# A change to a kernel

A Trainium2 kernel in raw Bass. Each change is traced through the code before it is run; then its result is given, and at the end why.

## The inputs

From the reference program:

~~~python
D_MODEL = 1024
BATCH = 1
SEQ = 256
DEPTH = 2
GRID_W = 64
CTX_LEN = 256
H_M = 4
DH_M = 128
M_W = H_M * DH_M
H_A = 8
H_KV = 2
DH_A = 64
A_Q = H_A * DH_A
A_KV = H_KV * DH_A
GQA_GROUP = H_A // H_KV
WINDOW = 128
WIN_BLOCK = 128
ROPE_THETA = 10000.0
AB_WIDTHS = (M_W, M_W, M_W, M_W, 4 * H_M, A_Q, A_KV, A_KV)
MIX_W = M_W + A_Q
H_C = 4
DK_C = 128
DV_C = 256
C_K = H_C * DK_C
C_V = H_C * DV_C
GATE_RANK = 16
GATE_TAU = 16.0
C_WIDTHS = (C_K, C_K, C_V, C_V, 2 * GATE_RANK)
CHUNK = 64
N_KEYS = 128
N_EXPERTS = N_KEYS * N_KEYS
PEER_HEADS = 8
PEER_TOPK = 16
PEER_KEY_DIM = 256
PEER_HALF = PEER_KEY_DIM // 2
PEER_CHUNK = 128
N_EVEN = (DEPTH + 1) // 2
N_ODD = DEPTH // 2
DEEPNORM_ALPHA = (2 * DEPTH) ** 0.25
DEEPNORM_BETA = (8 * DEPTH) ** -0.25
LN_EPS = 1e-5
DEPTH_2 = 1
EPS = 1e-6
CONV_WIDTH = 4
N_BRANCHES = 3
GMLP_WIDTH = D_MODEL
GMLP_GROUPS = 8
GMLP_GROUP_DIM = GMLP_WIDTH // GMLP_GROUPS
GMLP_CHUNK = 128
LRU_WIDTH = D_MODEL
LRU_HEADS = 8
LRU_C = 8.0
def setup_inputs(seed=0):
    out = dict(first_inputs(seed))
    for name, value in second_inputs(seed + 1).items():
        if name != "x":
            out[name + "_2"] = value
    return out
def setup_inputs(seed=0):
    import zlib
    import numpy as np
    out = dict(_drawn_inputs(seed))
    spreads = {}
    factors = {'b_mod': 4.77,
     'ab_norm_w': 8.0,
     'ab_sink': 8.0,
     'gla_gate_up': 3.091,
     'gla_norm_w': 8.0,
     'peer_wq': 5.851,
     'peer_keys': 5.783,
     'peer_u': 6.449,
     'peer_v': 5.739,
     'lru_b_r_2': 8.0,
     'lru_b_i_2': 7.497,
     'gmlp_ln_g_2': 2.722,
     'gmlp_ln_b_2': 3.053}
    for name, (base, spread) in spreads.items():
        noise = np.random.default_rng([zlib.crc32(name.encode()), seed]).standard_normal(out[name].shape)
        drawn = base * np.exp(spread * noise) if base else spread * noise
        out[name] = __import__('jax').numpy.asarray(drawn.astype(out[name].dtype))
    for name, factor in factors.items():
        out[name] = (out[name] * factor).astype(out[name].dtype)
    return out
~~~

## The kernel

This version passes the check below. Parts that the changes do not touch are left out, as marked.

~~~python
import math
from contextlib import ExitStack, contextmanager
import numpy as np
import concourse.bass as bass
from concourse import mybir
from concourse.alu_op_type import AluOpType as ALU
F32 = mybir.dt.float32
U32 = mybir.dt.uint32
ACT = mybir.ActivationFunctionType
AX_X = mybir.AxisListType.X
P = 128
D = 1024
KC = D // P
SEQ = 256
CTX = 256
TOK = CTX + SEQ
TT = TOK // P
BANK = 512
DEPTH = 2
# ... lines 20 to 26 left out
class Stage:
    def __init__(self, nc, name, ctx):
        self.nc, self.name, self.ctx, self.sems = nc, name, ctx, []
    def sem(self, name):
        s = self.ctx.enter_context(self.nc.semaphore(f"{self.name}_{name}"))
        self.sems.append(s)
        return s
    def sb(self, name, shape, dt=F32):
        return self.ctx.enter_context(self.nc.sbuf_tensor(f"{self.name}_{name}", shape, dt))
    def ps(self, name, shape, dt=F32):
        return self.ctx.enter_context(self.nc.psum_tensor(f"{self.name}_{name}", shape, dt))
# ... lines 38 to 40 left out
        st = Stage(nc, name, ctx)
# ... lines 42 to 45 left out
class Link:
    def __init__(self, eng, sem, base=0):
        self.eng, self.sem, self.n = eng, sem, base
    def __call__(self, ins):
        self.n = self.n + 1
        ins.then_inc(self.sem, 1)
        self.eng.wait_ge(self.sem, self.n)
class Weights:
    def __init__(self, nc, ctx, plan):
        self.slots = ctx.enter_context(nc.sbuf_tensor("weight_slots", [P, 2, KC, BANK], F32))
        self.loaded = [ctx.enter_context(nc.semaphore(f"weights_loaded{s}")) for s in range(2)]
        self.plan = plan
        self.at = 0
        self.n = 0
    def tiles(self, entry):
        _, w, n_cols, kb = entry
        rows = w.rearrange("(b k p) n -> b p k n", p=P, k=KC)
        return [(rows[b], n0, min(BANK, n_cols - n0)) for n0 in range(0, n_cols, BANK) for b in range(kb)]
    def ahead(self, i):
        at = self.at
# ... lines 66 to 72 left out
    def load(self, sp, i, n0=None):
        tile = self.ahead(i)
        if tile is None:
            return
        rows, first, width = tile
        slot = (self.n + i) % 2
        sp.dma_start(self.slots[:, slot, :, 0:width], rows[:, :, ds(first if n0 is None else n0, width)]).then_inc(self.loaded[slot], 16)
# ... lines 80 to 84 left out
    def count(self, i, turn):
        before = (self.n + 1 - (self.n + i) % 2) // 2
        return 16 * before + 16 * turn + 16
def stage_linear(nc, name, weights, act_t, tiles, out, feature=False, func=None, side=None, rows=None):
    planned, w, n_cols, kb = weights.plan[weights.at]
# ... lines 90 to 110 left out
    both = func is None and len(groups(BANK)) > 1 and side is None
    with stage(nc, name) as st:
# ... lines 113 to 121 left out
        def multiply(pe, i, width, turn, half, b, t):
            slot = (weights.n + i) % 2 if isinstance(i, int) else (weights.n + half) % 2
            pe.wait_ge(weights.loaded[slot], weights.count(i if isinstance(i, int) else half, turn))
# ... lines 125 to 142 left out
        def empty(eng, mine, n_steps, n0, width, half, dve, tile):
            eng.wait_ge(mm_done, n_steps + 2)
            todo = [x for x in groups(width) if not both or x[3] % 2 == (1 if dve else 0)]
            for i, (g, rows, cols, bank, col) in enumerate(todo):
                src = acc[0:rows, half, bank, col:col + cols]
                if by_tile:
                    f = ds(tile * (BANK // P) + g, 1)
                    dst, src = flat[:, :, f, :].rearrange("p m o t -> p m (o t)"), src.rearrange("p (m t) -> p m t", t=P)
                else:
                    dst = flat[0:rows, where(n0, g, cols)]
                if dve:
                    ins = nc.vector.tensor_copy(dst, src)
                else:
                    ins = nc.scalar.activation(dst, src, func or ACT.Copy)
                if i == len(todo) - 1:
                    ins.then_inc(mine, 1)
            if not todo:
                eng.sem_inc(mine, 1)
        pairs = full // 2 if kb == 1 and full >= 4 and not side else 0
# ... lines 162 to 169 left out
        with nc.Block() as block:
            @block.sync
            def _(sp):
# ... lines 173 to 178 left out
                if looped:
                    with sp.Fori(0, looped) as i:
                        for s in range(2):
                            sp.wait_ge(mm_done, i * 2 + (s + 3))
                            weights.load(sp, s + 2, i * (2 * BANK) + (s + 2) * BANK)
                for i in range(2 * looped, steps):
                    sp.wait_ge(mm_done, i + 3)
                    weights.load(sp, i + 2)
                if rows:
                    sp.wait_ge(rows_loaded, 16 * len(rows.pairs))
                    rows.there = True
            @block.tensor
            def _(pe):
                pe.sem_inc(mm_done, 2)
                def one(t, n0, width, half, turn):
                    for b in range(kb):
                        i = t * kb + b
                        multiply(pe, i, width, i // 2 if isinstance(i, int) else turn, half, b, t)
                run(pe, one)
                for at in range(steps * len(groups(BANK)), len(parts)):
                    do("tensor", pe, at)
            @block.scalar
            def _(act):
                act.sem_inc(act_out, 2)
                def one(t, n0, width, half, turn):
                    per = kb * len(groups(BANK))
                    if side:
                        for at in range(t * per, (t + 1) * per):
                            do("scalar", act, at)
                    empty(act, act_out, t * kb + kb, n0, width, half, False, t)
                run(act, one)
                for at in range(steps * len(groups(BANK)), len(parts)):
                    do("scalar", act, at)
            @block.vector
            def _(dve):
                dve.sem_inc(dve_out, 2)
                if both:
                    run(dve, lambda t, n0, width, half, turn: empty(dve, dve_out, t * kb + kb, n0, width, half, True, t))
                for at in range(len(parts)):
# ... lines 218 to 244 stand in the diff
                    link = Link(dve, chain)
                    for i in range(len(tiles)):
                        make(link, i).then_inc(made, 1)
# ... lines 248 to 254 stand in the diff
                    for k in range(per):
                        c = per * q + k
                        last = nc.tensor.transpose(ps[:, i % 4, k, :], src[:, tiles[m], c * P:(c + 1) * P], ident)
# ... lines 258 to 266 stand in the diff
def turn_parts(nc, st, ident, src, dst, tiles, chunks, banks=2, ready=None, per_part=2):
    per = min(4, chunks)
    turned, emptied = st.sem("turn_done"), st.sem("turn_emptied")
    ps = st.ps("turn", [P, banks, 4, P])
    quads = [(m, q) for m in range(len(tiles)) for q in range(chunks // per)]
    def part(lo, hi):
        def tensor(pe):
            if lo == 0 and ready:
                ready(pe)
            for i in range(lo, hi):
                m, q = quads[i]
                if i >= banks:
                    pe.wait_ge(emptied, i - banks + 1)
                for k in range(per):
                    c = per * q + k
                    last = nc.tensor.transpose(ps[:, i % banks, k, :], src[:, tiles[m], c * P:(c + 1) * P], ident)
                last.then_inc(turned, 1)
        def scalar(act):
            for i in range(lo, hi):
                m, q = quads[i]
                act.wait_ge(turned, i + 1)
                nc.scalar.activation(dst[:, per * q:per * q + per, m * P:(m + 1) * P], ps[:, i % banks, 0:per, :], ACT.Copy).then_inc(emptied, 1)
        return {"tensor": tensor, "scalar": scalar}
    parts = [part(lo, min(lo + per_part, len(quads))) for lo in range(0, len(quads), per_part)]
    return parts, emptied, len(quads)
class Modulation:
    def __init__(self, nc, st, weights, name, silu_c, bias, mod_rows, first, banks):
        planned, _, n, _ = weights.plan[weights.at]
        assert planned == name, (planned, name)
        self.nc, self.weights, self.silu_c, self.banks = nc, weights, silu_c, banks
        self.tiles = n // BANK
        self.bias, self.mod_rows, self.first = bias, mod_rows, first
        self.bias_sb = st.sb("mod_bias", [2, 2, BANK])
        self.rows = st.sb("mod_rows", [2, 2, BANK])
        self.used, self.taken = st.sem("mod_used"), st.sem("mod_taken")
        self.bias_loaded = [st.sem(f"mod_bias_loaded{s}") for s in range(2)]
# ... lines 303 to 307 left out
    def tensor(self, pe, u, units):
        for step in self.share(u, units):
            i, k = divmod(step, KC)
            slot = (self.weights.n + i) % 2
            if k == 0:
                pe.wait_ge(self.weights.loaded[slot], self.weights.count(i, i // 2))
                if i >= len(self.banks):
                    pe.wait_ge(self.taken, i - len(self.banks) + 1)
            ins = self.nc.tensor.matmul(self.banks[i % len(self.banks)][0:2, :], self.silu_c[:, k, :], self.weights.slots[:, slot, k, :],
                                        start=(k == 0), stop=(k == KC - 1))
            if k == KC - 1:
                ins.then_inc(self.used, 1)
    def vector(self, dve, u, units):
        for step in self.share(u, units):
# ... lines 322 to 325 left out
            dve.wait_ge(self.used, i + 1)
            dve.wait_ge(self.bias_loaded[s], 16 * turn + 16)
            if turn:
                dve.wait_ge(self.stored[s], 16 * turn)
            ins = self.nc.vector.tensor_tensor(self.rows[:, s, :], self.banks[i % len(self.banks)][0:2, :], self.bias_sb[:, s, :], ALU.add)
            if (self.first + i * BANK) // D in (1, 4):
                ins.then_inc(self.link_sem, 1)
                self.links = self.links + 1
                dve.wait_ge(self.link_sem, self.links)
                ins = self.nc.vector.tensor_scalar(self.rows[:, s, :], self.rows[:, s, :], 1.0, None, ALU.add)
            ins.then_inc(self.taken, 1)
    def sync(self, sp):
        def bias(i):
            at = self.first + i * BANK
            if i < self.tiles:
                sp.dma_start(self.bias_sb[:, i % 2, :], self.bias[at:at + BANK].partition_broadcast(2)).then_inc(self.bias_loaded[i % 2], 16)
        bias(0)
        bias(1)
        for i in range(self.tiles):
            sp.wait_ge(self.used, i + 1)
            self.weights.load(sp, i + 2)
            sp.wait_ge(self.taken, i + 1)
            at = self.first + i * BANK
            sp.dma_start(self.mod_rows[:, at:at + BANK], self.rows[:, i % 2, :]).then_inc(self.stored[i % 2], 16)
            bias(i + 2)
        for s in range(2):
            sp.wait_ge(self.stored[s], 16 * ((self.tiles + 1 - s) // 2))
    def done(self):
        self.weights.n += self.tiles
        self.weights.at += 1
def stage_conditions(nc, weights, c, c_ctx, silu_c):
    with stage(nc, "conditions") as st:
        cols = st.sb("cols", [P, KC, 2])
        loaded = st.sem("loaded")
        with nc.Block() as block:
            @block.sync
            def _(sp):
                sp.dma_start(cols[:, :, 0], c.rearrange("a (k p) -> p (a k)", p=P), allow_slow_non_contiguous=True).then_inc(loaded, 16)
                sp.dma_start(cols[:, :, 1], c_ctx.rearrange("(k p) -> p k", p=P), allow_slow_non_contiguous=True).then_inc(loaded, 16)
                weights.begin(sp)
            @block.scalar
# ... lines 367 to 391 stand in the diff
        self.buffer = sb(f"{name}_rows", [P, len(sources), D])
        self.pairs = [(self.buffer[:, i, :], src.partition_broadcast(P)) for i, src in enumerate(sources)]
        n = len(gates)
        self.norm_rows = n + 2
        self.gate = {m: self.buffer[:, i, :] for i, (ms, _) in enumerate(gates) for m in ms}
        self.weight, self.bias = self.buffer[:, n, :], self.buffer[:, n + 1, :]
        self.mod = {m: (self.buffer[:, n + 2 + 2 * i, :], self.buffer[:, n + 3 + 2 * i, :]) for i, (ms, _, _) in enumerate(mods) for m in ms}
        self.there = False
    def load(self, eng, sem, mod_sem=None):
        for i, (dst, src) in enumerate(self.pairs):
            eng.dma_start(dst, src).then_inc(mod_sem if mod_sem is not None and i >= self.norm_rows else sem, 16)
def stage_residual_norm(nc, name, x, y, tiles, rows, weights=None, turn=None, keys=None, loads=()):
    with stage(nc, name) as st:
        loaded, chain, var_ready, std_ready = st.sem("loaded"), st.sem("chain"), st.sem("var_ready"), st.sem("std_ready")
        keys_loaded, made, turned, emptied = st.sem("keys_loaded"), st.sem("made"), st.sem("turned"), st.sem("emptied")
        stats = st.sb("stats", [P, 2, 6])
        agg = st.sb("agg", [P, 4, 2])
        std = st.sb("std", [P, 4])
        rstd = st.sb("rstd", [P, 4])
        ps = st.ps("turned", [P, 4, 4, P])
        mods_loaded = st.sem("mods_loaded")
        quads = []
        if keys:
            for q in range(HALVES // 4):
                quads.append((0, [keys[1][:, c, :] for c in range(4 * q, 4 * q + 4)], keys[2][:, 4 * q:4 * q + 4, :]))
        if turn:
            ident, h, h_t = turn
            for i in range(len(tiles)):
                for q in range(KC // 4):
                    quads.append((i + 1, [h[:, i, c * P:(c + 1) * P] for c in range(4 * q, 4 * q + 4)], h_t[:, 4 * q:4 * q + 4, i * P:(i + 1) * P]))
        with nc.Block() as block:
            @block.sync
            def _(sp):
                if not rows.there:
                    rows.load(sp, loaded, mods_loaded)
                if keys:
                    sp.dma_start(keys[1], keys[0]).then_inc(keys_loaded, 16)
                if weights:
                    weights.begin(sp)
                for dst, src, there in loads:
                    sp.dma_start(dst, src).then_inc(there, 16)
            @block.vector
            def _(dve):
# ... lines 435 to 437 left out
                def sums(i):
# ... lines 439 to 441 left out
                    nc.vector.bn_stats(stats[:, 0, :], x[:, m, 0:BANK]).then_inc(chain, 1)
# ... lines 443 to 445 left out
                    nc.vector.tensor_scalar(agg[:, i, 1:2], agg[:, i, 1:2], LN_EPS, None, ALU.add).then_inc(var_ready, 1)
                def normalise(i):
# ... lines 448 to 453 left out
                    if turn:
                        scale, shift = rows.mod[m]
                        if not rows.there:
                            dve.wait_ge(mods_loaded, 16 * (len(rows.pairs) - rows.norm_rows))
                        link(nc.vector.tensor_tensor(h[:, i, :], x[:, m, :], scale, ALU.mult))
                        nc.vector.tensor_tensor(h[:, i, :], h[:, i, :], shift, ALU.add).then_inc(made, 1)
# ... lines 460 to 464 left out
            if quads:
                @block.tensor
                def _(pe):
                    if keys:
                        pe.wait_ge(keys_loaded, 16)
                    for i, (tile, blocks, _) in enumerate(quads):
                        if tile:
                            pe.wait_ge(made, tile)
                        if i >= 4:
                            pe.wait_ge(emptied, i - 3)
                        for k, src in enumerate(blocks):
                            last = nc.tensor.transpose(ps[:, i % 4, k, :], src, ident)
                        last.then_inc(turned, 1)
            @block.scalar
            def _(act):
                def copy(i):
                    act.wait_ge(turned, i + 1)
                    nc.scalar.activation(quads[i][2], ps[:, i % 4, :, :], ACT.Copy).then_inc(emptied, 1)
# ... lines 483 to 493 left out
H_A, H_KV, DH_A = 8, 2, 64
# ... lines 495 to 505 left out
def stage_gates(nc, act_t, w, gate_b, ident, sel, g_cols, m_rows):
    with stage(nc, "gates") as st:
        wg = st.sb("w", [P, KC, 16])
        wq = st.sb("w_quadrants", [P, KC, 4, 32])
        bias = st.sb("bias", [4, 4])
# ... lines 511 to 515 left out
        rows = st.sb("rows", [4, 2, 2, TOK])
        ps = st.ps("ps", [P, BANK])
        pc = st.ps("pc", [P, 2, TT, 2, 4])
        loaded, mm_done, g_ready = st.sem("loaded"), st.sem("mm_done"), st.sem("g_ready")
        ln_ready, chain, m_ready, e_ready, rows_ready, cols_done = (
            st.sem(x) for x in ("ln_ready", "chain", "m_ready", "e_ready", "rows_ready", "cols_done"))
        achain, spread = st.sem("achain"), st.sem("spread")
        with nc.Block() as block:
            @block.tensor
            def _(pe):
# ... lines 526 to 530 left out
                pe.wait_ge(rows_ready, 1)
# ... lines 532 to 538 left out
            def _(act):
                link = Link(act, achain)
                act.dma_start(wg[:, :, :], w.rearrange("(k p) n -> p k n", p=P)).then_inc(loaded, 16)
                act.dma_start(bias[:, :], gate_b.rearrange("d y h -> h (d y)"), allow_slow_non_contiguous=True).then_inc(loaded, 16)
# ... lines 543 to 545 left out
                for d in range(2):
                    link(nc.scalar.activation(tmp[:, d, :], g[:, 2 * d + 1, :], ACT.Abs))
                    link(nc.scalar.activation(tmp[:, d, :], tmp[:, d, :], ACT.Exp, scale=-1.0))
                    nc.scalar.activation(tmp[:, d, :], tmp[:, d, :], ACT.Ln, bias=1.0).then_inc(ln_ready, 1)
                for d in range(2):
                    act.wait_ge(m_ready, d + 1)
                    nc.scalar.activation(mm[:, d, 1, :], mm[:, d, 1, :], ACT.Exp, scale=-1.0).then_inc(e_ready, 1)
            @block.vector
            def _(dve):
# ... lines 555 to 560 left out
                for d in range(2):
                    dve.wait_ge(ln_ready, d + 1)
                    for seg in range(2):
                        sl = slice(seg * SEQ, (seg + 1) * SEQ)
                        src = (lambda ap: ap[:, sl]) if d == 0 else (lambda ap: reversed_time(ap, seg))
# ... lines 566 to 568 left out
                    for seg in range(2):
                        sl = slice(seg * SEQ, (seg + 1) * SEQ)
                        src = (lambda ap: ap[:, sl]) if d == 0 else (lambda ap: reversed_time(ap, seg))
# ... lines 572 to 574 left out
                    nc.vector.tensor_tensor(mm[:, d, 1, :], mm[:, d, 0, :], scan[:, d, 1, :], ALU.add).then_inc(m_ready, 1)
                for d in range(2):
                    dve.wait_ge(e_ready, d + 1)
                    for seg in range(2):
                        sl = slice(seg * SEQ, (seg + 1) * SEQ)
                        src = (lambda ap: ap[:, sl]) if d == 0 else (lambda ap: reversed_time(ap, seg))
# ... lines 581 to 583 left out
                last.then_inc(rows_ready, 1)
# ... lines 585 to 587 left out
def stage_mlstm(nc, qk_t, v_aug, g_cols, m_rows, sel, far, hm, weights, mod_args):
    with stage(nc, "mlstm") as st:
# ... lines 590 to 596 left out
        scored, m_sent, far_ready, e_ready, w_ready, out_done, out_taken, chain = (
            st.sem(x) for x in ("scored", "m_sent", "far_ready", "e_ready", "w_ready", "out_done", "out_taken", "chain"))
        units = [(h, d) for h in range(H_M) for d in range(2)]
        ps_mod = st.ps("mod", [P, BANK])
        mod = Modulation(nc, st, weights, "mod0_rest", *mod_args, 2 * D, [ps_mod[:, :]])
        def out_ap(t, cols):
            return ps_o[:, t // 2, (t % 2) * 256:(t % 2) * 256 + cols]
        with nc.Block() as block:
            @block.tensor
            def _(pe):
                for u, (h, d) in enumerate(units):
# ... lines 608 to 619 left out
                    for t in range(TT):
                        src = sources(d, t)
# ... lines 622 to 639 left out
            def _(sp):
                mod.sync(sp)
            @block.vector
            def _(dve):
                link = Link(dve, chain)
                for u, (h, d) in enumerate(units):
# ... lines 646 to 648 left out
                    nc.vector.tensor_tensor(m_far[:, :], ps_m[:, :], far[:, d, :], ALU.add).then_inc(far_ready, 1)
# ... lines 650 to 671 left out
                    dve.sem_inc(out_taken, 1)
# ... lines 673 to 675 left out
        chain = st.sem("chain")
        with nc.Block() as block:
            @block.vector
            def _(dve):
                link = Link(dve, chain)
                link(nc.vector.memset(v_aug[:, :, :, P:P + 1].rearrange("p m h o -> p (m h) o"), 1.0))
                for m in range(TT):
                    link(nc.vector.tensor_copy(v_aug[:, m, :, 0:P], v[:, m, :].rearrange("p (h e) -> p h e", e=P)))
def stage_attention(nc, qkv, cos, sin, bars, sink, ident, cat, weights, mod_args):
    heads = H_A + H_KV
    scale = DH_A ** -0.5
    with stage(nc, "attn") as st:
# ... lines 688 to 697 left out
        ps_t = st.ps("turn", [P, 2, BANK])
# ... lines 699 to 703 left out
        loaded, rotated, turned, copied, scored, masked, max_ready, exped, p_turned, p_copied, out_done, out_taken, chain, achain = (
            st.sem(x) for x in names)
        units = [(m, kv, j) for m in range(TT) for kv in range(H_KV) for j in range(GROUP)]
        mod = Modulation(nc, st, weights, "mod1_first", *mod_args, 0, [ps_t[:, i, :] for i in range(2)])
        def keys(m):
            return CTX if m < 2 else TOK
        with nc.Block() as block:
            @block.sync
            def _(sp):
                sp.dma_start(sink_b[:, :], sink.partition_broadcast(P)).then_inc(loaded, 16)
                mod.sync(sp)
# ... lines 715 to 784 left out
            def _(dve):
# ... lines 786 to 806 left out
                def first(u):
# ... lines 808 to 813 left out
                    if m < 2:
                        ins = nc.vector.tensor_copy(s_sb[:, b, 0:n], ps_s[:, b, 0:n])
                    else:
                        ins = nc.vector.tensor_tensor(s_sb[:, b, 0:n], ps_s[:, b, 0:n], bars[:, m - 2, :], ALU.add)
# ... lines 818 to 840 left out
        rows = st.sb("rows", [P, n])
# ... lines 842 to 844 left out
        loaded, chain, ss_ready, rs_ready, gated = (st.sem(x) for x in ("loaded", "chain", "ss_ready", "rs_ready", "gated"))
        with nc.Block() as block:
            @block.scalar
            def _(act):
                act.dma_start(rows[:, :], norm_w.partition_broadcast(P)).then_inc(loaded, 16)
                for i, m in enumerate(tiles):
                    act.wait_ge(ss_ready, i + 1)
                    nc.scalar.activation(rs[:, i, :], ss[:, i, :], ACT.Sqrt).then_inc(rs_ready, 1)
                for i, m in enumerate(tiles):
                    if gate is not None:
                        nc.scalar.activation(gate[:, m, :], gate[:, m, :], gate_func).then_inc(gated, 1)
# ... lines 856 to 880 left out
def stage_peer(nc, name, h, h_t, group, n_groups, wq, wq_slots, wq_loaded, wq_before, k_t, u, v, iota, ident, layer, y, slots, landed, landed0):
    RING = TOPK // 2
# ... lines 883 to 935 left out
            def _(sp):
                for visit in range(2, visits):
                    sp.wait_ge(q_done, 2 * visit)
                    sp.dma_start(wq_slots[:, visit % 2, :, :], wq[visit % HEADS]).then_inc(wq_loaded[visit % 2], 16)
                for s in range(2):
                    sp.wait_ge(wq_loaded[s], wq_before + 16 * visits // 2)
# ... lines 942 to 1166 left out
H_C, DV_C, RANK = 4, 256, 16
# ... lines 1168 to 1178 left out
        bias = st.sb("bias", [P, 2, H_C])
# ... lines 1180 to 1194 left out
        ps_mod = st.ps("mod", [P, BANK])
        mod = Modulation(nc, st, weights, "mod1_rest", *mod_args, 2 * D, [ps_mod[:, :]])
# ... lines 1197 to 1203 left out
            def _(sp):
                sp.dma_start(wl[:, :, :], low_w.rearrange("(k p) n -> p k n", p=P)).then_inc(loaded, 16)
                sp.dma_start(up[:, :, :], gate_up.rearrange("d r n -> r d n")).then_inc(loaded, 16)
                for d in range(2):
                    sp.dma_start(bias[:, d, :], gate_b[d].rearrange("(h p) -> p h", p=P), allow_slow_non_contiguous=True).then_inc(loaded, 16)
                mod.sync(sp)
# ... lines 1210 to 1386 left out
LT = SEQ // P
GROUPS = 8
S_HEADS, S_DIM, S_GROUPS = 16, 64, 4
def norm_parts(st, x, off, w, b, eps):
    rows = st.sb("ln_rows", [P, 2, D])
# ... lines 1392 to 1394 left out
    loaded, chain, var_ready, std_ready, normed = (st.sem(f"ln_{n}") for n in ("loaded", "chain", "var_ready", "std_ready", "normed"))
    def sync(sp):
        sp.dma_start(rows[:, 0, :], w.partition_broadcast(P)).then_inc(loaded, 16)
        sp.dma_start(rows[:, 1, :], b.partition_broadcast(P)).then_inc(loaded, 16)
    def vector(dve):
        link = Link(dve, chain)
# ... lines 1401 to 1418 left out
def gmlp_parts(nc, st, uv, ln_w, ln_b, w_s, b_s, ident, keep, ya, ya_t):
# ... lines 1420 to 1422 left out
    loaded, turned, masked, mixed, read, chain = (st.sem(f"mix_{n}") for n in ("loaded", "turned", "masked", "mixed", "read", "chain"))
    ps = st.ps("mix", [P, GROUPS, P])
    norm, normed = norm_parts(st, uv, D, ln_w, ln_b, EPS2)
    def sync(sp):
        sp.dma_start(w[:, 0, :].rearrange("t (g s) -> t g s", s=P), w_s.rearrange("g t s -> t g s")).then_inc(loaded, 16)
        sp.dma_start(b[:, :], b_s.rearrange("g t -> t g"), allow_slow_non_contiguous=True).then_inc(loaded, 16)
# ... lines 1429 to 1437 left out
        def tensor(pe):
            pe.wait_ge(masked, 1)
            pe.wait_ge(normed, c + 1)
            if c:
                pe.wait_ge(read, c)
            for g in range(GROUPS):
                last = nc.tensor.matmul(ps[:, g, :], wt[:, g, :], uv[:, c, D + g * P:D + (g + 1) * P], start=True, stop=True)
            last.then_inc(mixed, 1)
        def vector(dve):
            dve.wait_ge(mixed, c + 1)
            o = ya[:, c, :].rearrange("p (g e) -> p g e", e=P)
            nc.vector.tensor_tensor(o, ps[:, :, :], b[:, :].unsqueeze(2).to_broadcast([P, GROUPS, P]), ALU.add).then_inc(read, 1)
            dve.wait_ge(read, c + 1)
            nc.vector.tensor_tensor(ya[:, c, :], ya[:, c, :], uv[:, c, 0:D], ALU.mult).then_inc(chain, 1)
        return {"tensor": tensor, "vector": vector}
    turns, _, _ = turn_parts(nc, st, ident, ya, ya_t, range(LT), KC, ready=lambda pe: pe.wait_ge(chain, LT))
# ... lines 1454 to 1458 left out
    loaded, chain, silu_done = (st.sem(f"{tag}_{n}") for n in ("loaded", "chain", "silu_done"))
    def sync(sp):
        for k in range(taps):
            sp.dma_start(wc[:, k, :], w[k].rearrange("(c p) -> p c", p=P), allow_slow_non_contiguous=True).then_inc(loaded, 16)
        sp.dma_start(bc[:, :], b.rearrange("(c p) -> p c", p=P), allow_slow_non_contiguous=True).then_inc(loaded, 16)
# ... lines 1464 to 1480 left out
def lru_parts(nc, st, x, gate, w_r, b_r, w_i, b_i, lam, x_ready):
    wr = st.sb("wr", [P, GROUPS, P])
    wi = st.sb("wi", [P, GROUPS, P])
    cols = st.sb("cols", [P, 6, GROUPS])
# ... lines 1485 to 1488 left out
    ps = st.ps("gates", [P, 2, 2, SEQ])
    names = "loaded gated emptied ln_ready loga_ready tanh_ready a_ready root_in root_out chain achain".split()
    loaded, gated, emptied, ln_ready, loga_ready, tanh_ready, a_ready, root_in, root_out, chain, achain = (st.sem(n) for n in names)
    def sync(sp):
        sp.dma_start(wr[:, :, :], w_r.rearrange("h i j -> i h j")).then_inc(loaded, 16)
        sp.dma_start(wi[:, :, :], w_i.rearrange("h i j -> i h j")).then_inc(loaded, 16)
        for n, src in enumerate((b_r, b_i, lam)):
            sp.dma_start(cols[:, n, :], src.rearrange("(c p) -> p c", p=P), allow_slow_non_contiguous=True).then_inc(loaded, 16)
    def decay(act):
        link = Link(act, achain)
# ... lines 1499 to 1503 left out
        def tensor(pe):
            pe.wait_ge(loaded, 80)
            x_ready(pe)
            for h in (h0, h0 + 1):
                if h >= 2:
                    pe.wait_ge(emptied, h - 1)
                nc.tensor.matmul(ps[:, h % 2, 0, :], wr[:, h, :], x[:, h, :], start=True, stop=True)
                nc.tensor.matmul(ps[:, h % 2, 1, :], wi[:, h, :], x[:, h, :], start=True, stop=True).then_inc(gated, 1)
# ... lines 1512 to 1526 left out
        link = Link(dve, chain)
# ... lines 1528 to 1548 left out
def ssd_parts(nc, st, act_t, w_dt, dt_bias, a_log, d_skip, xbc, x_tok, z, ident, sel, far, y, xdt):
# ... lines 1550 to 1559 left out
    ps_c = st.ps("cb", [P, LT, SEQ])
# ... lines 1561 to 1566 left out
     mult_done, y_taken, chain, achain) = (st.sem(f"ssd_{n}") for n in names)
    dve_link = Link(nc.vector, chain)
    def sync(sp):
        sp.dma_start(wd[:, :, :], w_dt.rearrange("(k p) n -> p k n", p=P)).then_inc(loaded, 16)
        sp.dma_start(par[:, 0:1], dt_bias.rearrange("(h o) -> h o", o=1)).then_inc(loaded, 16)
        sp.dma_start(par[:, 1:2], a_log.rearrange("(h o) -> h o", o=1)).then_inc(loaded, 16)
        sp.dma_start(dsk[:, :], d_skip.partition_broadcast(P)).then_inc(loaded, 16)
# ... lines 1574 to 1579 left out
        link = Link(act, achain)
# ... lines 1581 to 1589 left out
        link = dve_link
# ... lines 1591 to 1596 left out
    def col_tensor(pe):
        pe.wait_ge(cum_ready, 1)
        for c in range(LT):
            for n, r in enumerate((2, 4)):
                at = 256 + (2 * c + n) * S_HEADS
# ... lines 1602 to 1604 left out
        link = dve_link
# ... lines 1606 to 1650 left out
    def head_weights(dve, h):
# ... lines 1652 to 1657 left out
        nc.vector.tensor_tensor(w[:, b, 1, P:SEQ], ps_c[:, 1, P:SEQ], e[:, b, 1, P:SEQ], ALU.mult).then_inc(w_ready, 1)
    def head_take(dve, h):
        dve.wait_ge(mult_done, h // 2 * 2 + 2)
        hs = slice(h * S_DIM, (h + 1) * S_DIM)
        nc.vector.scalar_tensor_tensor(y[:, :, hs], x_tok[:, :, hs], dsk[:, h:h + 1], ps_y[:, h % 2, :, 0:S_DIM], ALU.mult, ALU.add).then_inc(y_taken, 1)
    def pair(j):
        hs = [h for h in (2 * j, 2 * j + 1) if h < S_HEADS]
        before = [h for h in (2 * j - 2, 2 * j - 1) if h >= 0]
        def tensor(pe):
            if j == 0:
                pe.wait_ge(xdt_ready, 1)
            for h in before:
                multiply(pe, h)
            for h in hs:
                send(pe, h)
# ... lines 1673 to 1677 left out
        def vector(dve):
            for h in hs:
                head_far(dve, h)
            for h in before:
                head_take(dve, h)
            for h in hs:
                head_weights(dve, h)
            if not hs:
                dve.wait_ge(y_taken, S_HEADS)
                dve_link(nc.vector.tensor_tensor(y[:, :, :], y[:, :, :], z[:, :, :], ALU.mult))
# ... lines 1688 to 1690 left out
def gate_parts(nc, st, g, b_gate, branches, out):
    rows = st.sb("gate_rows", [P, 3, D])
    loaded, biased, gated, chain = (st.sem(f"gate_{n}") for n in ("loaded", "biased", "gated", "chain"))
    link = Link(nc.vector, chain)
# ... lines 1695 to 1697 left out
    def sync(sp):
        for i in range(3):
            sp.dma_start(rows[:, i, :], b_gate[i].partition_broadcast(P)).then_inc(loaded, 16)
    def bias(dve):
        dve.wait_ge(loaded, 48)
        for c, i in order:
            nc.vector.tensor_tensor(logits(c, i), logits(c, i), rows[:, i, :], ALU.add).then_inc(biased, 1)
# ... lines 1705 to 1708 left out
    def products(dve):
        for n, (c, i) in enumerate(order[:2 * LT]):
            dve.wait_ge(gated, n + 1)
            if i == 0:
                link(nc.vector.tensor_tensor(out[:, c, :], logits(c, i), branches[i][:, c, :], ALU.mult))
            else:
                link(nc.vector.tensor_tensor(logits(c, i), logits(c, i), branches[i][:, c, :], ALU.mult))
                link(nc.vector.tensor_tensor(out[:, c, :], out[:, c, :], logits(c, i), ALU.add))
    return [{"sync": sync, "vector": bias, "scalar": sigmoid}, {"vector": products}]
def stage_rms(nc, name, x, g, out, ident, added=None, out_t=None, stored=None, loads=()):
    with stage(nc, name) as st:
# ... lines 1720 to 1722 left out
        loaded, chain, ss_ready, rs_ready, made, turned, emptied, out_stored = (
            st.sem(n) for n in ("loaded", "chain", "ss_ready", "rs_ready", "made", "turned", "emptied", "out_stored"))
        ps = st.ps("turned", [P, 4, 4, P])
        quads = [(m, q) for m in range(LT) for q in range(KC // 4)] if out_t is not None else []
        with nc.Block() as block:
            if loads or stored is not None:
                @block.sync
                def _(sp):
                    for dst, src in loads:
                        sp.dma_start(dst, src).then_inc(loaded, 16)
                    if stored is not None:
                        for m in range(LT):
                            sp.wait_ge(made, m + 1)
                            sp.dma_start(stored[:, m, :], out[:, m, :]).then_inc(out_stored, 16)
                        sp.wait_ge(out_stored, 16 * LT)
            @block.vector
            def _(dve):
                link = Link(dve, chain)
                for m in range(LT):
# ... lines 1742 to 1744 left out
                    nc.vector.tensor_scalar(ss[:, m:m + 1], ss[:, m:m + 1], 1.0 / D, EPS2, ALU.mult, ALU.add).then_inc(ss_ready, 1)
                if loads:
                    dve.wait_ge(loaded, 16 * len(loads))
                for m in range(LT):
                    dve.wait_ge(rs_ready, m + 1)
                    link(nc.vector.reciprocal(rs[:, m:m + 1], rs[:, m:m + 1]))
                    nc.vector.scalar_tensor_tensor(out[:, m, :], x[:, m, :], rs[:, m:m + 1], g, ALU.mult, ALU.mult).then_inc(made, 1)
            if quads:
                @block.tensor
                def _(pe):
                    for i, (m, q) in enumerate(quads):
                        pe.wait_ge(made, m + 1)
                        for k in range(4):
                            c = 4 * q + k
                            last = nc.tensor.transpose(ps[:, i, k, :], out[:, m, c * P:(c + 1) * P], ident)
                        last.then_inc(turned, 1)
            @block.scalar
            def _(act):
                for m in range(LT):
                    act.wait_ge(ss_ready, m + 1)
                    nc.scalar.activation(rs[:, m:m + 1], ss[:, m:m + 1], ACT.Sqrt).then_inc(rs_ready, 1)
                for i, (m, q) in enumerate(quads):
                    act.wait_ge(turned, i + 1)
                    nc.scalar.activation(out_t[:, 4 * q:4 * q + 4, m * P:(m + 1) * P], ps[:, i, :, :], ACT.Copy)
def stage_ops(nc, name, make):
    with stage(nc, name) as st:
        chain = st.sem("chain")
        with nc.Block() as block:
            @block.vector
            def _(dve):
                make(Link(dve, chain))
def weight_plan(a):
    plan = []
    def some(w, *parts):
        for name, at, n in parts:
# ... lines 1780 to 1804 left out
def buffers(nc, ctx):
    return lambda name, shape, dt=F32: ctx.enter_context(nc.sbuf_tensor(name, shape, dt))
# ... lines 1807 to 1812 left out
    tiles = token_tiles(TT)
    with ExitStack() as ctx:
        sb = buffers(nc, ctx)
# ... lines 1816 to 1841 left out
        sb = buffers(nc, ctx)
# ... lines 1843 to 1859 left out
    ident = consts["ident"][:, :]
    tiles = token_tiles(LT)
# ... lines 1862 to 1864 left out
        sb = buffers(nc, ctx)
        h_t = sb("b_h_t", [P, KC, SEQ])
# ... lines 1867 to 1921 left out
def shape_constants():
# ... lines 1923 to 1925 left out
    cos = np.concatenate([np.ones((CTX, 32)), np.cos(ang)]).astype(np.float32)
    sin = np.concatenate([np.zeros((CTX, 32)), np.sin(ang)]).astype(np.float32)
# ... lines 1928 to 1940 left out
        "sel": sel,
        "iota": np.tile(np.arange(TOPK, dtype=np.float32), (P, 1)),
        "sees": np.stack([seen, seen.T], 1).astype(np.float32),
    }
def build(nc, a, const_d, out):
    mod_rows = nc.dram_tensor("mod_rows", [DEPTH, 2, 6 * D], F32, kind="Internal").ap()
    def row(layer, context, chunk):
        return mod_rows[layer, 1 if context else 0, chunk * D:(chunk + 1) * D]
    def mods(layer, chunk, n_ctx=2):
        return [((0, 1), row(layer, True, chunk + 1), row(layer, True, chunk)),
                ((2, 3), row(layer, False, chunk + 1), row(layer, False, chunk))]
    def peer_keys(layer):
        return a["peer_keys"][layer].rearrange("h two n k -> n (h two) k")
    with ExitStack() as ctx:
        sb = buffers(nc, ctx)
        consts = {k: sb(f"const_{k}", list(v.shape)) for k, v in const_d.items()}
        x = sb("x_tiles", [P, TT, D])
# ... lines 1958 to 1980 stand in the diff
                wq_slots = buffers(nc, c2)("l0_query_weights", [P, 2, KC, 2 * P])
                wq = [a["query_weights"][0, i] for i in range(HEADS)]
                with ExitStack() as c3:
                    sb = buffers(nc, c3)
                    keys = sb("l0_keys", [P, HALVES, P])
                    rows = NormRows(sb, "l0_ln1", [((0, 1), row(0, True, 2)), ((2, 3), row(0, False, 2))], ln(0, 0), mods(0, 3))
                    stage_linear(nc, "ab_out", weights, h_t, token_tiles(TT), y, rows=rows)
                    stage_residual_norm(nc, "l0_ln1", x, y, both, rows, turn=(ident, h, h_t), keys=(peer_keys(0), keys[:, :, :], keys_t),
                                        loads=[(wq_slots[:, i, :, :], wq[i], wq_loaded[i]) for i in range(2)])
                peer(nc, weights, "l0_peer", 0, *L0_GROUP, consts, a, (wq, wq_slots[:, :, :, :], wq_loaded, 0), keys_t, h[:, :, :], h_t[:, :, :],
                     y[:, :, :], landed, 0)
            with ExitStack() as c2:
                rows = NormRows(buffers(nc, c2), "l0_ln2", [((0, 1), row(0, True, 5)), ((2, 3), row(0, False, 5))], ln(0, 1), mods(1, 0))
                stage_residual_norm(nc, "l0_ln2", x, y, both, rows, weights=weights, turn=(ident, h, h_t))
            mixer_c(nc, weights, consts, a, h, h_t, y, mod_args[1])
            with ExitStack() as c2:
                keys_t = buffers(nc, c2)("l1_keys_t", [P, HALVES + 4, P])
# ... lines 1998 to 2006 left out
                peer(nc, weights, "l1_peer", 1, LT, 1, consts, a, (wq, wq_slots[:, :, :, :], wq_loaded, 16 * HEADS * L0_GROUP[1] // 2), keys_t,
# ... lines 2008 to 2011 left out
        second_block(nc, weights, consts, a, x[:, 2:4, :], x[:, 0:2, :], out)
def kernel(**inputs):
# ... lines 2014 to 2016 left out
    arrays, a, const_d = {}, {}, {}
# ... lines 2018 to 2023 left out
    for name, value in shape_constants().items():
        arrays[f"constant_{name}"] = value
        const_d[name] = nc.dram_tensor(f"constant_{name}", value.shape, F32, kind="ExternalInput").ap()
# ... lines 2027 to 2030 left out
~~~

## The check

Each version is built for the chip and then run in the instruction-level simulator with its race detector on. The run must end, and the outputs must be finite and agree with the reference within bounds. A version can fail by a data race, a semaphore race, a deadlock, NaN or inf, wrong values, a read of memory that it has not written, or a refusal by the build. The simulator fills memory that was never written with NaN and refuses most reads of bytes that still belong to an earlier tile.

## Change 1, to the kernel above

~~~diff
--- before.py
+++ after.py
@@ -218,27 +218,16 @@
                     do("vector", dve, at)
     weights.n += steps
     weights.at += 1
-def stage_transpose(nc, name, ident, src, dst, tiles, chunks, mod=None, x=None, make=None):
+def stage_transpose(nc, name, ident, src, dst, tiles, chunks, make=None):
     with stage(nc, name) as st:
-        loaded = st.sem("loaded")
         made = st.sem("made")
         turned = st.sem("turned")
         emptied = st.sem("emptied")
         chain = st.sem("chain")
         ps = st.ps("turned", [P, 4, 4, P])
-        rows = st.sb("rows", [P, 4, D]) if mod else None
         per = min(4, chunks)
         quads = [(m, q) for m in range(len(tiles)) for q in range(chunks // per)]
         with nc.Block() as block:
-            if mod:
-                @block.vector
-                def _(dve):
-                    link = Link(dve, chain)
-                    dve.wait_ge(loaded, 32 * len(mod))
-                    for i, (ms, _, _) in enumerate(mod):
-                        for m in ms:
-                            link(nc.vector.tensor_tensor(src[:, m, :], x[:, m, :], rows[:, 2 * i, :], ALU.mult))
-                            nc.vector.tensor_tensor(src[:, m, :], src[:, m, :], rows[:, 2 * i + 1, :], ALU.add).then_inc(made, 1)
             if make:
                 @block.vector
                 def _(dve):
@@ -248,7 +237,7 @@
             @block.tensor
             def _(pe):
                 for i, (m, q) in enumerate(quads):
-                    if mod or make:
+                    if make:
                         pe.wait_ge(made, m + 1)
                     if i >= 4:
                         pe.wait_ge(emptied, i - 3)
@@ -258,9 +247,6 @@
                     last.then_inc(turned, 1)
             @block.scalar
             def _(act):
-                for i, (_, scale, shift) in enumerate(mod or []):
-                    act.dma_start(rows[:, 2 * i, :], scale.partition_broadcast(P)).then_inc(loaded, 16)
-                    act.dma_start(rows[:, 2 * i + 1, :], shift.partition_broadcast(P)).then_inc(loaded, 16)
                 for i, (m, q) in enumerate(quads):
                     act.wait_ge(turned, i + 1)
                     nc.scalar.activation(dst[:, per * q:per * q + per, m * P:(m + 1) * P], ps[:, i % 4, 0:per, :], ACT.Copy).then_inc(emptied, 1)
@@ -367,25 +353,107 @@
             def _(act):
                 act.wait_ge(loaded, 32)
                 nc.scalar.activation(silu_c[:, :, :], cols[:, :, :], ACT.Silu)
-def stage_first_modulation(nc, weights, silu_c, bias, mod_rows, pairs):
+def stage_first_modulation(nc, weights, silu_c, bias, pairs, x, h_t, ident):
     with stage(nc, "mod0") as st:
-        loaded = st.sem("loaded")
+        loaded, rows_ready, turned_rows, cols_ready, rows_free = (st.sem(n) for n in ("loaded", "rows_ready", "turned_rows", "cols_ready", "rows_free"))
+        turned, emptied, chain = st.sem("turned"), st.sem("emptied"), st.sem("chain")
+        bias_loaded = st.sem("bias_loaded")
         ps = st.ps("mod", [P, 2, BANK])
-        mod = Modulation(nc, st, weights, "mod0_first", silu_c, bias, mod_rows, 0, [ps[:, i, :] for i in range(2)])
+        ps_c = st.ps("cols", [P, 2, BANK // 2, 2])
+        ps_t = st.ps("x_turned", [P, 4, 4, P])
+        first = [st.sem(f"mod_{n}") for n in ("used", "taken")]
+        used, taken = first
+        bias_sb = st.sb("bias", [2, 4, BANK])
+        rows = st.sb("rows", [2, 2, BANK])
+        cols = st.sb("mod_cols", [P, 2, KC, 2])
+        n_tiles = 4
+        planned, _, n, _ = weights.plan[weights.at]
+        assert planned == "mod0_first" and n == n_tiles * BANK, planned
+        quads = [(m, q) for m in range(TT) for q in range(KC // 4)]
         with nc.Block() as block:
             @block.sync
             def _(sp):
+                sp.dma_start(bias_sb[:, :, :].rearrange("c i n -> c (i n)"), bias[0:n_tiles * BANK].partition_broadcast(2)).then_inc(bias_loaded, 16)
                 for dst, src in pairs:
                     sp.dma_start(dst, src).then_inc(loaded, 16)
-                mod.sync(sp)
-                sp.wait_ge(loaded, 16 * len(pairs))
+                for i in range(n_tiles):
+                    sp.wait_ge(used, i + 1)
+                    weights.load(sp, i + 2)
             @block.tensor
             def _(pe):
-                mod.tensor(pe, 0, 1)
+                def products(i):
+                    slot = (weights.n + i) % 2
+                    pe.wait_ge(weights.loaded[slot], weights.count(i, i // 2))
+                    if i >= 2:
+                        pe.wait_ge(taken, i - 1)
+                    for k in range(KC):
+                        last = nc.tensor.matmul(ps[0:2, i % 2, :], silu_c[:, k, :], weights.slots[:, slot, k, :], start=(k == 0), stop=(k == KC - 1))
+                    last.then_inc(used, 1)
+                def turn_rows(i):
+                    pe.wait_ge(rows_ready, i + 1)
+                    if i >= 2:
+                        pe.wait_ge(cols_ready, i - 1)
+                    for j in range(4):
+                        last = nc.tensor.matmul(ps_c[:, i % 2, j, :], rows[:, i % 2, j * P:(j + 1) * P], ident[0:2, 0:2], start=True, stop=True)
+                    last.then_inc(turned_rows, 1)
+                products(0)
+                products(1)
+                pe.wait_ge(loaded, 16 * len(pairs))
+                turn_rows(0)
+                turn_rows(1)
+                for i, (m, q) in enumerate(quads):
+                    if i >= 4:
+                        pe.wait_ge(emptied, i - 3)
+                    for k in range(4):
+                        c = 4 * q + k
+                        last = nc.tensor.transpose(ps_t[:, i % 4, k, :], x[:, m, c * P:(c + 1) * P], ident)
+                    last.then_inc(turned, 1)
+                products(2)
+                products(3)
+                turn_rows(2)
+                turn_rows(3)
+            @block.scalar
+            def _(act):
+                for i, (m, q) in enumerate(quads):
+                    act.wait_ge(turned, i + 1)
+                    nc.scalar.activation(h_t[:, 4 * q:4 * q + 4, m * P:(m + 1) * P], ps_t[:, i % 4, :, :], ACT.Copy).then_inc(emptied, 1)
             @block.vector
             def _(dve):
-                mod.vector(dve, 0, 1)
-    mod.done()
+                link = Link(dve, chain)
+                def take_rows(i):
+                    dve.wait_ge(used, i + 1)
+                    if i >= 2:
+                        dve.wait_ge(turned_rows, i - 1)
+                    ins = nc.vector.tensor_tensor(rows[:, i % 2, :], ps[0:2, i % 2, :], bias_sb[:, i, :], ALU.add)
+                    if i < 2:
+                        ins.then_inc(taken, 1)
+                        dve.wait_ge(taken, i + 1)
+                        dve.sem_inc(rows_ready, 1)
+                    else:
+                        ins.then_inc(taken, 1)
+                        dve.wait_ge(taken, i + 1)
+                        nc.vector.tensor_scalar(rows[:, i % 2, :], rows[:, i % 2, :], 1.0, None, ALU.add).then_inc(rows_ready, 1)
+                def take_cols(i):
+                    dve.wait_ge(turned_rows, i + 1)
+                    nc.vector.tensor_copy(cols[:, i // 2, i % 2 * 4:i % 2 * 4 + 4, :], ps_c[:, i % 2, 0:4, :]).then_inc(cols_ready, 1)
+                def shape(i):
+                    dve.wait_ge(cols_ready, i + 3)
+                    dve.wait_ge(emptied, len(quads))
+                    for c in range(4 * i, 4 * i + 4):
+                        for cond, at in ((0, CTX), (1, 0)):
+                            block_t = h_t[:, c, at:at + SEQ]
+                            nc.vector.tensor_scalar(block_t, block_t, cols[:, 1, c, cond:cond + 1], cols[:, 0, c, cond:cond + 1], ALU.mult, ALU.add)
+                dve.wait_ge(bias_loaded, 16)
+                for i in range(n_tiles):
+                    take_rows(i)
+                    if i:
+                        take_cols(i - 1)
+                        if i == 3:
+                            shape(0)
+                take_cols(3)
+                shape(1)
+    weights.n += n_tiles
+    weights.at += 1
 class NormRows:
     def __init__(self, sb, name, gates, ln, mods=()):
         sources = [g for _, g in gates] + list(ln) + [r for _, scale, shift in mods for r in (scale, shift)]
@@ -1958,23 +2026,22 @@
         weights = Weights(nc, ctx, weight_plan(a))
         landed = [ctx.enter_context(nc.semaphore(f"row_landed{k}")) for k in range(TOPK)]
         wq_loaded = [ctx.enter_context(nc.semaphore(f"query_weights_loaded{k}")) for k in range(2)]
-        silu_c = sb("silu_c", [P, KC, 2])
-        stage_conditions(nc, weights, a["c"], a["c_ctx"], silu_c)
-        stage_first_modulation(nc, weights, silu_c[:, :, :], a["b_mod"][0], mod_rows[0], [(consts[k][tuple([slice(None)] * len(d.shape))], d) for k, d in const_d.items()] + [
-            (x[:, 0:2, :], a["ctx"][0].rearrange("(m p) d -> p m d", p=P)),
-            (x[:, 2:4, :], a["x"][0].rearrange("(m p) d -> p m d", p=P))])
         ident = consts["ident"][:, :]
         with ExitStack() as c1:
             sb = buffers(nc, c1)
             h = sb("h_tiles", [P, TT, D])
             h_t = sb("h_t", [P, KC, TOK])
             y = sb("y_tiles", [P, TT, D])
+            silu_c = sb("silu_c", [P, KC, 2])
+            stage_conditions(nc, weights, a["c"], a["c_ctx"], silu_c)
+            stage_first_modulation(nc, weights, silu_c[:, :, :], a["b_mod"][0], [(consts[k][tuple([slice(None)] * len(d.shape))], d) for k, d in const_d.items()] + [
+                (x[:, 0:2, :], a["ctx"][0].rearrange("(m p) d -> p m d", p=P)),
+                (x[:, 2:4, :], a["x"][0].rearrange("(m p) d -> p m d", p=P))], x, h_t, ident)
             mod_args = [(silu_c[:, :, :], a["b_mod"][i], mod_rows[i]) for i in range(DEPTH)]
             both = [(i, i) for i in range(TT)]
             latents = [(2 + i, i) for i in range(LT)]
             def ln(layer, i):
                 return a["ln_w"][layer, i], a["ln_b"][layer, i]
-            stage_transpose(nc, "l0_mod1", ident, h, h_t, range(TT), KC, mod=mods(0, 0), x=x)
             mixer_ab(nc, weights, consts, a, h, h_t, y, *mod_args)
             with ExitStack() as c2:
                 keys_t = buffers(nc, c2)("l0_keys_t", [P, HALVES + 4, P])
~~~

### Trace

1. Hunks in diff order.
 - `stage_transpose` drops `mod`, `x`, the `loaded` semaphore, the `rows` buffer, the vector block that made `src`, and the scalar DMAs; `made` is now waited on only under `if make:`.
 - `stage_first_modulation` is rewritten: PSUM `ps`, `ps_c`, `ps_t`; SBUF `bias_sb`, `rows`, `cols`; new semaphores. It drops `Modulation` and the store to `mod_rows`, and writes `h_t` directly.
 - `build`: `silu_c`, `stage_conditions` and the modulation move inside `c1`; the `l0_mod1` call disappears.

2. PSUM space. `ps` is 2·512·4 = 4096 B, 2 banks. `ps_c` is 2·256·2·4 = 4096 B, 2 banks, so index `i % 2` selects a bank. `ps_t` is 4·4·128·4 = 8192 B, 4 banks. The sum is 8 of 8 banks, which fits exactly. In SBUF the stage holds 8 KiB of bias, 4 KiB of rows and 128 B of columns, beside h, h_t, y and x at 16 KiB each and weights at 32 KiB; this is far from 208 KiB.

3. Do the weight slots stay consistent? The sync loop does `sp.wait_ge(used, i + 1)` then `weights.load(sp, i + 2)`: tile 2 enters slot 0's parity after products(0) completes, tile 3 after products(1). `weights.count(i, i // 2)` and the final `weights.n += n_tiles`, `weights.at += 1` match `Modulation.tensor` and `done`. The assert needs n = 2048; the rest pass starts at `2 * D` = 2048, which agrees.

4. The mod rows. For i=0, PE fills `ps[0:2, 0]` and increments `used` to 1. DVE waits for it, adds bias and raises `taken` to 1, waits for that, then `dve.sem_inc(rows_ready, 1)`. The increment follows a wait on completion, so it is not the early-increment hazard of a sequencer instruction. `bias_loaded` at 16 was awaited first, and one DMA raises it. For i=2, the add raises `taken` to 3, DVE waits, and the in-place `+ 1.0` raises `rows_ready` to 3. Tiles 0 and 1 are chunk 0 (shift); tiles 2 and 3 are chunk 1 (scale), matching the old test `// D in (1, 4)`.

5. Can `rows` be overwritten under PE? take_rows(2) writes `rows[:, 0]` after `turned_rows` ≥ 1, so turn_rows(0) has finished; take_rows(3) waits for 2. Bank 0 of `ps` is refilled by products(2) after `taken` ≥ 1, and bank 1 by products(3) after 2. Both directions are closed.

6. turn_rows. Stationary `rows[:, i % 2, j*P:(j+1)*P]` is [2,128], moving `ident[0:2, 0:2]` is [2,2], and the output is [128,2]: columns j. `ident` arrives in this stage; `pe.wait_ge(loaded, 16 * len(pairs))` precedes turn_rows(0) and also covers `x`. Four `start=True` matmuls share a bank; the Trainium skill's PSUM page says the start clears bits and not data, and nothing accumulates here, so earlier columns keep their values.

7. ps_c reuse and collisions. turn_rows(2) writes bank 0 after `cols_ready` ≥ 1; turn_rows(3) writes bank 1 after 2. take_cols(0) reads bank 0 while turn_rows(1) is in bank 1. The skill's collision rule concerns the same bank and quadrant, and those never overlap. In `ps_t`, quad 4 waits `emptied` ≥ 1 before bank 0, and quad 7 waits for 4.

8. Is there a cycle? PE: products 0,1; turn 0,1; 8 quads; products 2,3; turn 2,3. DVE: rows0, rows1, cols0, rows2, cols1, rows3, cols2, shape0, cols3, shape1. PE turn_rows(0) and (1) need rows0 and rows1, which need `bias_loaded` 16 and `used` 1 and 2. The quads need ACT, which needs only `turned`. products(2) needs taken 1. DVE rows2 needs used 3. PE products(3) needs taken 2. rows3 needs used 4 and turned_rows 2. PE turn_rows(2) needs rows_ready 3 and cols_ready 1, both earlier in DVE order. turn_rows(3) needs rows_ready 4 and cols_ready 2, raised before DVE blocks on cols2. Every wait is met.

9. shape. shape(0) waits `cols_ready` ≥ 3: `cols[:, 0, 0:4]` came from take_cols(0) and `cols[:, 1, 0:4]` from take_cols(2). shape(1) waits for 4, covering take_cols(1) and (3), which fill entries 4 to 7. The Trainium skill's vector page warns that a [P,1] operand just written on the same engine is read stale without a semaphore; these waits are that semaphore. `emptied` ≥ 8 (TT·KC/4 = 4·2) means every ACT write to `h_t` has landed. Each in-place `tensor_scalar` covers a distinct (c, segment) block with identical source and destination, so neighbours do not overlap.

10. Which condition goes where? `cols[:, :, 0]` in stage_conditions is `c`, column 1 is `c_ctx`. x tiles 0 and 1 hold ctx, landing at h_t columns 0..255. The pairs `(0, CTX), (1, 0)` therefore match the old `mods(0, 0)`. Per channel the result is x·(scale+1)+shift, with chunk c = 4·(i%2)+j and the partition the position in it, which is the layout of a transposed `h_t`.

11. Removed writes. `mod_rows[0]` columns 0..2047 are no longer stored. Printed readers for layer 0 use chunks 2, 5 and `mods(0, 3)`; `mods(0, 0)` went with the call. `h` is no longer written before `mixer_ab`, whose body is left out, so whether it reads `h` first cannot be told; the printed linear stages take `h_t`, and l0_ln1 writes `h` itself. `silu_c` now dies with `c1`, and its users through `mod_args` are inside it.

12. Leftovers. `rows_free` and `chain` are unused. The sync engine no longer waits on `loaded`, but PE does before the block ends. Other `stage_transpose` callers are not printed; the kept `make` path has its own `made` and `chain`.

13. Weighing. No printed fault survives. The riskiest new access is the in-place `h_t` shaping by `cols`, closed by `dve.wait_ge(cols_ready, i + 3)` and `dve.wait_ge(emptied, len(quads))`. What remains is the unseen use of `h` in `mixer_ab`. The forecast is a pass.

Verdict before the run: it passes the check (chance of passing: 88 in 100).

### Result

The version passed the check. It also gave the right result on a Trainium2 chip.

## Why change 1 passed

A near version failed with a data race:

~~~text
PsumBankConflict: PSUM bank conflict (core 0): DVE READ(mod0_cols) and the earlier PE WRITE(mod0_cols) both use PSUM bank 2, partitions 0-31, and nothing orders them: the earlier instruction is PE instruction #24 and engine DVE is only synchronized with PE instructions through #20.
Prior Instruction I-137 :  PE Matmult out=[dt.float32@mod0_cols_set+14:[[16, 128], [1, 2]]] in=[dt.float32@const_ident_set:[[128, 2], [1, 2]], dt.float32@mod0_rows_set+896:[[1024, 2], [1, 128]]] start_tensor_calc=True stop_tensor_calc=True tile_size=(32, 128) tile_position=(0, 0)  update:S[mod0_turned_rows]++1
[cut]
~~~

From that version to this one:

~~~diff
--- before.py
+++ after.py
@@ -360,5 +360,5 @@
         bias_loaded = st.sem("bias_loaded")
         ps = st.ps("mod", [P, 2, BANK])
-        ps_c = st.ps("cols", [P, 2, 4, 2])
+        ps_c = st.ps("cols", [P, 2, BANK // 2, 2])
         ps_t = st.ps("x_turned", [P, 4, 4, P])
         first = [st.sem(f"mod_{n}") for n in ("used", "taken")]
@@ -436,5 +436,5 @@
                 def take_cols(i):
                     dve.wait_ge(turned_rows, i + 1)
-                    nc.vector.tensor_copy(cols[:, i // 2, i % 2 * 4:i % 2 * 4 + 4, :], ps_c[:, i % 2, :, :]).then_inc(cols_ready, 1)
+                    nc.vector.tensor_copy(cols[:, i // 2, i % 2 * 4:i % 2 * 4 + 4, :], ps_c[:, i % 2, 0:4, :]).then_inc(cols_ready, 1)
                 def shape(i):
                     dve.wait_ge(cols_ready, i + 3)
~~~

The easiest place to break is the two-slot buffer `ps_c`, which PE fills for tile i+1 while DVE empties tile i. `take_cols(i)` waits only for `turned_rows` ≥ i + 1, so nothing orders it against the matmuls of `turn_rows(i + 1)`. That is sound only if the two slots lie in different PSUM banks. The line that makes it so is `ps_c = st.ps("cols", [P, 2, BANK // 2, 2])`: each slot is 256·2·4 = 2048 B, one whole bank, so `i % 2` selects a bank.

The near version declared `[P, 2, 4, 2]`: each slot was 32 B, and both lay in one bank. Its message names that: DVE READ and PE WRITE of `mod0_cols`, both in PSUM bank 2. The write starts at element 14, which is slot 1, j = 3 (8 + 3·2), the last matmul of a `turn_rows` with odd i. The matmul carries the `turned_rows` increment, and DVE was synchronized only through PE #20, four matmuls earlier. The read is likely `take_cols(0)` against `turn_rows(1)`.

The rule is on the skill's PSUM page and in the message: two engines must be ordered per bank and quadrant, not per address. The read became `ps_c[:, i % 2, 0:4, :]` to match the wider slot.

The trace in hindsight. Step 7 decided it: it named `take_cols(0)` reading one bank while `turn_rows(1)` writes the other, and step 2 supplied the 4096 B, 2 banks behind that. The semaphore walk in steps 3 to 5 and 8 agrees with the code on recount. Step 11 rested on left-out lines, whether `mixer_ab` reads `h` or chunks 0 and 1 of `mod_rows[0]` first; the pass settles that for the simulator's check, and the right result on the chip agrees. Step 12 likewise left the other `stage_transpose` callers unprinted; the pass shows that none broke.

To carry over. When a change adds a double-buffered PSUM tile that one engine fills while another empties it, compute each slot's bytes and check that the slots fall in different 2 KiB banks, or that a wait orders the two engines.
